# A change to a kernel

A Trainium2 kernel in raw Bass. Each change is traced through the code before it is run; then its result is given, and at the end why.

## The inputs

From the reference program:

~~~python
D_MODEL = 1024
BATCH = 1
SEQ = 512
DEPTH = 1
CHUNK = 64
POOL_WIDTH = D_MODEL // 2
POOL_GROUPS = 4
POOL_GROUP_DIM = POOL_WIDTH // POOL_GROUPS
POOL_WINDOWS = (2, 4, 8, 16)
CONV_WIDTH = D_MODEL // 2
CONV_K = 31
D_FF = 4 * D_MODEL
IN_COLS = POOL_WIDTH + 2 * CONV_WIDTH + 2 * D_MODEL
EPS = 1e-6
NSA_HEADS = 8
NSA_KV_GROUPS = 2
NSA_HPG = NSA_HEADS // NSA_KV_GROUPS
NSA_HEAD_DIM = 64
N_NSA_BRANCH = 3
CMP_LEN = 32
CMP_STRIDE = 16
CMP_HIDDEN = 128
SLC_LEN = 64
SLC_TOPK = 16
WINDOW = 512
Q_BLOCK = 128
FORCE_SCORE = 1.0e4
GLA_HEADS = 4
GLA_DK = 64
GLA_DV = 128
GLA_GATE_RANK = 16
GLA_GATE_TAU = 16.0
GLA_CHUNK = 64
ROPE_THETA = 500000.0
ROPE_DIM = NSA_HEAD_DIM // 4
D_FF_2 = (8 * D_MODEL + 3 * 256 - 1) // (3 * 256) * 256
NEG_INF = -1e30
NSA_Q_COLS = NSA_HEADS * NSA_HEAD_DIM
NSA_KV_COLS = N_NSA_BRANCH * 2 * NSA_KV_GROUPS * NSA_HEAD_DIM
NSA_GATE_COLS = NSA_HEADS * N_NSA_BRANCH
GLA_QK_COLS = GLA_HEADS * GLA_DK
GLA_V_COLS = GLA_HEADS * GLA_DV
def setup_inputs(seed=0):
    out = dict(first_inputs(seed))
    for name, value in second_inputs(seed + 1).items():
        if name != "x":
            out[name + "_2"] = value
    return out
def setup_inputs(seed=0):
    import zlib
    import numpy as np
    out = dict(_drawn_inputs(seed))
    spreads = {}
    factors = {'conv_b': 2.851,
     'conv_ln_b': 5.95,
     'norm_mix_2': 6.48,
     'cmp_pe_k_2': 8.0,
     'cmp_pe_v_2': 38.038,
     'cmp_k_w1_2': 3.97,
     'cmp_k_w2_2': 4.038,
     'gla_gate_b_2': 5.708,
     'gla_norm_2': 8.0,
     'norm_ffn_2': 17.057}
    for name, (base, spread) in spreads.items():
        noise = np.random.default_rng([zlib.crc32(name.encode()), seed]).standard_normal(out[name].shape)
        drawn = base * np.exp(spread * noise) if base else spread * noise
        out[name] = jnp.asarray(drawn.astype(out[name].dtype))
    for name, factor in factors.items():
        out[name] = (out[name] * factor).astype(out[name].dtype)
    return out
~~~

## The kernel

This version passes the check below. Parts that the changes do not touch are left out, as marked.

~~~python
import numpy as np
import concourse.bass as bass
from concourse import mybir
from contextlib import ExitStack
P = 128
T = 512
D = 1024
KT = D // P
TT = T // P
POOL_G = 4
CONV_K = 31
CONV_C = 512
CC = CONV_C // P
EPS = 1e-6
SLAB = 256
HEADS, HD = 8, 64
# ... lines 17 to 22 left out
C2_Q, C2_KV, C2_GATE, C2_QG, C2_KG, C2_VG, C2_LR, C2_RG, C2_MG = 0, 512, 1280, 1304, 1560, 1816, 2328, 2344, 2856
# ... lines 24 to 36 left out
    def inc(self, ins):
        self.n += 1
        ins.then_inc(self.sem, 1)
    def wait(self, eng, back=0):
        eng.wait_ge(self.sem, self.n - back + self.extra)
    def enter(self, i, per):
        self.extra, self.start, self.per = i * per, self.n, per
    def leave(self, times):
        assert self.n - self.start == self.per, (self.n - self.start, self.per)
        self.n, self.extra = self.start + self.per * times, 0
# ... lines 47 to 57 left out
    for base in (0, HD):
# ... lines 59 to 78 left out
def build(nc, a, out):
    f32, f32r, bf16 = mybir.dt.float32, mybir.dt.float32r, mybir.dt.bfloat16
    ALU, ACT, AX = mybir.AluOpType, mybir.ActivationFunctionType, mybir.AxisListType
    ADD, SUB, MUL, MAX = ALU.add, ALU.subtract, ALU.mult, ALU.max
    def at(name, shape, dt, kb):
        return nc.alloc_sbuf_tensor_at(name, [P] + shape, dt, offset=16512 + int(kb * KB))
    def f(ap):
# ... lines 86 to 94 stand in the diff
    PV, CW = at("param_cols", [P], f32, CB + 2), at("conv_cols", [P], f32, CB + 2.5)
# ... lines 96 to 104 left out
    SB = 105
    SQ = [at(f"sq{i}", [T], f32, SB + 2 * i) for i in range(2)]
    HS = [at(f"h_now{i}", [T], f32, SB + 4 + 2 * i) for i in range(2)]
# ... lines 108 to 119 left out
    UP = [at(f"u_padded{i}", [16 + T], f32, R1 + (72.5, 84.5)[i]) for i in range(2)]
# ... lines 121 to 129 left out
    G = [nc.alloc_psum_tensor(f"gemm{i}", [P, T], f32) for i in range(4)]
    M = [nc.alloc_psum_tensor(f"misc{i}", [P, T], f32) for i in range(4)]
    ctx = ExitStack()
    sems = {}
    def S(name):
# ... lines 135 to 141 stand in the diff
            [("up0", 4, 2), ("up1", 4, 2), ("down0", 4, 2), ("up2", 4, 2), ("down1", 4, 2), ("up3", 4, 2),
# ... lines 143 to 145 left out
        PH[name] = (s_at, n, b_at, bps)
        s_at, b_at = s_at + n, b_at + n * bps
    N_SLABS = s_at
    BLOCKS_BEFORE = []
# ... lines 150 to 159 stand in the diff
        return ap.rearrange("(k p) c -> p k c", p=P)
    w_in, w_po, w_co, w_o = (tiles(a[n][0]) for n in ("w_in", "w_pool_out", "w_conv_out", "w_o"))
    w_up, w_down = tiles(a["w_up"][0]), tiles(a["w_down"][0])
    ds = bass.ds
    block = ctx.enter_context(nc.Block())
    CONST_DMAS = 5
    ONEB, GTH, GATES = at("one", [1], f32, CB + 8), at("gate_tanh_small", [TT, 24], f32, CB + 8.125), at("gates", [TT, 24], f32, CB + 8.5)
# ... lines 167 to 183 left out
    QR, QT = at("q_raw", [4, T], f32, R1 + 66), at("q_rope", [4, T], f32, R1 + 32)
    KR, VT = at("k_rope", [2, T], f32, R1 + 74), at("v_tokens", [2, TT, P], f32, R1 + 78)
    RAWC = at("kv_cmp_raw", [2, T], f32, R1 + 82)
    COS, SIN = at("cos", [T], f32, SB + 8), at("sin", [T], f32, R1 + 86)
    OBHI, OBLO = at("ob_hi", [4, T], f32r, R1 + 40), at("ob_lo", [4, T], f32r, R1 + 48)
# ... lines 189 to 205 left out
    FS = at("o_factor", [HEADS], f32, R1 + 86.875)
    OAHI, OALO = at("oa_hi", [4, T], f32r, R1 + 66), at("oa_lo", [4, T], f32r, R1 + 32)
    FG = [at(f"ffn_now{i}", [T], f32, R1 + 82 + 2 * i) for i in range(2)]
    OTK = at("out_tokens", [TT, D], f32, R1)
    read = [S(f"misc_read{i}") for i in range(4)]
    H2, F2 = 7 * KT, 4 * KT
    @block.sync
# ... lines 213 to 244 stand in the diff
            if ch:
                run(f"down{ch - 1}", w_down, k0=KT * (ch - 1))
# ... lines 247 to 277 stand in the diff
        gate_up("fup2", 2048)
        run("fdown1", w_d, k0=KT)
# ... lines 280 to 284 left out
        sp.wait_ge(S("stored"), 16 * KT)
# ... lines 286 to 313 stand in the diff
            for k in range(KT):
                pe.wait_ge(S("hhi_ready"), hi_base + k + 1)
                for b in range(blocks):
                    for w in (WHI, WLO):
                        nc.tensor.matmul(G[(m + b) % 4][:], w[par][:, k, P * b:P * b + P], HHI[:, k, :],
                                         start=k == 0 and w is WHI, stop=False)
            for b in range(blocks):
                for k in range(KT):
                    pe.wait_ge(S("hlo_ready"), lo_base + k + 1)
                    mm = nc.tensor.matmul(G[(m + b) % 4][:], WHI[par][:, k, P * b:P * b + P], HLO[:, k, :],
# ... lines 324 to 343 stand in the diff
                    pe.wait_ge(ready_sem, base + k + 1)
                x = src[:, k, :] if src is not None else SQ[k % 2][:]
# ... lines 346 to 376 left out
        def half_depth(name, j, hi, lo):
            s0, _, b0, _ = PH[name]
            pe.wait_ge(S("lo_done"), s0 + j + 1)
            for b in range(4):
                m = b0 + 4 * j + b
# ... lines 382 to 388 stand in the diff
        pe.wait_ge(S("conv_done"), CC)
        mean_of_tiles(512, CC, M[0], None, 0, S("ln_mean"), src=CV)
# ... lines 391 to 409 left out
        misc = [Count(x) for x in read]
# ... lines 411 to 416 left out
# ... lines 417 to 423 stand in the diff
# ... lines 424 to 445 left out
        def level(l):
# ... lines 447 to 450 left out
            for hd in range(GLA_H):
                bank, pp = take(hd), GLA_DK * (hd % 2)
# ... lines 453 to 456 left out
        def half(j, b):
            s = s0 + j
# ... lines 459 to 465 stand in the diff
# ... lines 466 to 533 left out
        bank = take(0)
# ... lines 535 to 538 left out
        bank = take(1)
# ... lines 540 to 556 left out
        for t in range(TT):
            bank = take(t // 2) if t % 2 == 0 else bank
# ... lines 559 to 562 left out
        for t in range(TT):
            if t % 2 == 0:
                misc[t // 2].wait(pe)
            bank = take((2 + t) % 4)
# ... lines 567 to 569 left out
        sM, _, mM, _ = PH["merge_a"]
# ... lines 571 to 583 stand in the diff
        def scores(step, g):
            t, q = step // 4, step % 4
            bank, w = take(g), t * P
# ... lines 587 to 591 left out
        def transpose_probs(step, g):
            t, q = step // 4, step % 4
            misc[g].wait(pe)
            bank = take(2)
# ... lines 596 to 598 left out
        def values(i, step, g):
            t, q = step // 4, step % 4
# ... lines 601 to 613 stand in the diff
            gate_matmuls(i, 0, 12)
            done = [12 + 72 * n // (8 * TT) for n in range(8 * TT + 1)]
            for step in range(4 * TT):
# ... lines 617 to 626 left out
# ... lines 627 to 634 stand in the diff
            for t in range(TT):
                mm = nc.tensor.transpose(bank[:, t * P:(t + 1) * P], OA[:, t, k * P:(k + 1) * P], IDENT[:])
            mm.then_inc(S("oa_T"), 1)
# ... lines 638 to 651 stand in the diff
        run("fup0", h(HHI), h(HLO), new_h=(5 * KT, H2 + 2 * KT))
        run("fup1", h(HHI), h(HLO))
# ... lines 654 to 658 left out
        for k in range(KT):
# ... lines 660 to 662 left out
            bank = M[k % 4]
# ... lines 664 to 667 left out
    def _(act):
        for dst, src in [(IDENT[:], a["c_ident"]), (ROWS_T[0:N_ROWS, :], a["rows"]),
                         (CROWS_T[0:CONV_K * CC, :], a["conv_w"][0].rearrange("k (c p) -> (k c) p", p=P))]:
            act.dma_start(dst, src).then_inc(S("rows_loaded"), 16)
        for dst, src in [(RECIP[:], a["c_recip"].rearrange("p (g n) -> p g n", n=16)),
# ... lines 673 to 675 left out
# ... lines 676 to 687 stand in the diff
# ... lines 688 to 695 left out
        def h_hi(base):
            for k in range(KT):
                act.wait_ge(S("hs_ready"), base + k + 1)
                nc.scalar.activation(HHI[:, k, :], HN[:, k, :], ACT.Copy).then_inc(S("hhi_ready"), 1)
        def run(name, evacuate, lo_slab=0, slabs=None):
# ... lines 701 to 711 stand in the diff
# ... lines 712 to 715 left out
        root.inc(nc.scalar.activation(ROOT4[:], SUM4[:], ACT.Sqrt, scale=1.0 / D, bias=EPSB[:]))
# ... lines 717 to 736 stand in the diff
                if g >= 2:
                    act.wait_ge(S("pooled_ready"), g - 1)
# ... lines 739 to 765 stand in the diff
# ... lines 766 to 768 left out
            if c >= 1:
                act.wait_ge(S("silu_ready"), c)
# ... lines 771 to 791 stand in the diff
                nc.scalar.activation(Y[:, j + 4 * i, :], G[m % 4][:], ACT.Copy).then_inc(S("y_ready"), 1)
# ... lines 793 to 832 left out
# ... lines 833 to 843 stand in the diff
            copy_out(m0 + 1 + j, QG[:, j, :], scale=GLA_DK ** -0.5)
# ... lines 845 to 964 left out
        sM, _, mM, _ = PH["merge_a"]
# ... lines 966 to 972 stand in the diff
                A_(GT[:, bl + 4 * i, :], G[m % 4][:], ACT.Tanh, scale=0.5).then_inc(evac[m % 4], 1)
            for step in range(4 * TT):
                t, q = step // 4, step % 4
                w = (t + 1) * P
                for g in range(2):
                    act.wait_ge(S("neg_ready"), 2 * step + g + 1 + 32 * i)
                    act.wait_ge(S("probs_T_full"), 2 * step + 1 + g + 32 * i)
# ... lines 980 to 986 stand in the diff
            A_(KNOW[:], KR[:, 1, :], ACT.Copy).then_inc(S("keys_moved"), 1)
            a_out(3)
# ... lines 989 to 995 stand in the diff
                act.wait_ge(S("sq_added"), base + max(j, 1) + 4 * i)
                A_(SQ[j % 2][:], XT[:, j + 4 * i, :], ACT.Square).then_inc(S("ysq_ready"), 1)
# ... lines 998 to 1000 left out
# ... lines 1001 to 1011 stand in the diff
# ... lines 1012 to 1019 left out
# ... lines 1020 to 1029 stand in the diff
            A_(OTK[:, :, k * P:(k + 1) * P], M[k % 4][:].rearrange("p (t d) -> p t d", d=P), ACT.Copy).then_inc(S("out_ready"), 1)
    @block.vector
    def _(dve):
        V = nc.vector
        V.memset(EPSB[:], EPS).then_inc(S("eps_ready"), 1)
        for n in (128, 512):
            V.memset(INV[n][:], 1.0 / n)
# ... lines 1037 to 1045 stand in the diff
            dve.wait_ge(S("root_ready"), root_at)
# ... lines 1047 to 1050 left out
        def h_lo(base, gain, hi_base=None):
# ... lines 1052 to 1067 left out
        def run(name, evacuate, lo_slab=0, slabs=None):
# ... lines 1069 to 1079 stand in the diff
        for k in range(4, KT):
# ... lines 1081 to 1084 left out
        step.inc(V.reciprocal(ROOT4[:], ROOT4[:]))
# ... lines 1086 to 1092 stand in the diff
        dve.wait_ge(S("cols_ready"), 2)
        for k in range(4):
# ... lines 1095 to 1101 stand in the diff
        V.tensor_copy(CMPMB[:], CMPM32[:]).then_inc(S("masks_ready"), 1)
        tap_at, taps_done = [0] * CC, [0] * CC
        def weave(n, *channels):
            while n and any(taps_done[c] < CONV_K for c in channels):
                for c in channels:
# ... lines 1107 to 1113 left out
                    else:
                        dve.wait_ge(S("vector_step"), tap_at[c])
                        ins = V.scalar_tensor_tensor(y, x, w, y, MUL, ADD)
# ... lines 1117 to 1126 left out
        def pooled(g):
# ... lines 1128 to 1134 left out
            V.tensor_tensor(PLD[:, g, 0:16], TMP16[:], u[:, 16:32], SUB).then_inc(S("pooled_ready"), 1)
# ... lines 1136 to 1178 stand in the diff
            gt = GT[:, k + KT * side, :]
# ... lines 1180 to 1186 stand in the diff
        for c in range(CC):
            step.inc(V.tensor_tensor(CV[:, c, :], CV[:, c, :], RSTD[:], MUL))
# ... lines 1189 to 1199 left out
                gated("pool_out", 5 + c // 2, 0)
# ... lines 1201 to 1207 stand in the diff
        for k in range(KT):
# ... lines 1209 to 1224 stand in the diff
                            gt = GT[:, k + 4 * i + KT * side, :]
                            V.scalar_tensor_tensor(gt, gt, 1.0, G[m % 4][:], ADD, MUL).then_inc(evac[m % 4], 1)
# ... lines 1227 to 1262 left out
        invert(6, (S("y_scaled"), 2 * KT))
# ... lines 1264 to 1273 stand in the diff
        dve.wait_ge(S("masks_small"), 1)
# ... lines 1275 to 1408 left out
        for t in range(TT):
            dve.wait_ge(S("cmp_out_full"), t + 1)
# ... lines 1411 to 1418 stand in the diff
                step.inc(V.reduce_max(NM[q % 2][:, g:g + 1], M[g][:, 0:(s // 4 + 1) * P], AX.X))
# ... lines 1420 to 1423 left out
            for s in range(4 * TT):
# ... lines 1425 to 1431 left out
                    continue
# ... lines 1433 to 1447 stand in the diff
            x = XT[:, j + 4 * i, :]
            V.tensor_tensor(x, x, G[m % 4][:], ADD).then_inc(evac[m % 4], 1)
# ... lines 1450 to 1452 left out
# ... lines 1453 to 1463 stand in the diff
                            V.scalar_tensor_tensor(HS[b][:], SQ[b][:], 1.0, G[m % 4][:], ADD, MUL).then_inc(evac[m % 4], 1)
# ... lines 1465 to 1477 left out
# ... lines 1478 to 1487 stand in the diff
                dve.wait_ge(S("out_T"), k - 1)
            V.scalar_tensor_tensor(HS[k % 2][:], XT[:, k, :], col("norm_final_2", k), RSTD[:], MUL, MUL).then_inc(S("hs_ready"), 1)
    @block.gpsimd
    def _(pool):
        Q = nc.gpsimd
        Q.memset(VP[:, :, 0:30], 0.0).then_inc(S("pads_ready"), 1)
        gstep = Count(S("gpsimd_step"))
        def window_sum(g):
            pool.wait_ge(*evac_at(2 * CC + g))
            src = UP[g % 2]
            for l in range(g + 1):
                sh, lo = 1 << l, (2 << l) - 1
# ... lines 1500 to 1504 left out
                ins = Q.tensor_tensor(dst[:, lo:16 + T], src[:, lo:16 + T], src[:, lo - sh:16 + T - sh], ADD)
# ... lines 1506 to 1509 left out
                src = dst
        pool.wait_ge(S("hlo_ready"), KT)
        for i in range(2):
            Q.memset(UP[i][:, 0:16], 0.0).then_inc(S("pads_ready"), 1)
        for g in range(POOL_G):
# ... lines 1515 to 1521 stand in the diff
                    pool.wait_ge(*evac_at(m - 1, i, 8))
                    pool.wait_ge(S("hlo_ready"), lo_base + k - 1 + 4 * i)
                    Q.tensor_tensor(HS[k % 2][:], GT[:, k + 4 * i, :], GT[:, KT + k + 4 * i, :], ADD).then_inc(S("merged_ready"), 1)
# ... lines 1525 to 1529 left out
            Q.tensor_tensor(HS[k % 2][:], GT[:, k, :], GT[:, KT + k, :], ADD).then_inc(S("merged_ready"), 1)
# ... lines 1531 to 1537 left out
        b0 = PH["wo"][2]
# ... lines 1539 to 1576 left out
# ... lines 1577 to 1589 stand in the diff
# ... lines 1590 to 1609 left out
~~~

## The check

Each version is built for the chip and then run in the instruction-level simulator with its race detector on. The run must end, and the outputs must be finite and agree with the reference within bounds. A version can fail by a data race, a semaphore race, a deadlock, NaN or inf, wrong values, a read of memory that it has not written, or a refusal by the build. The simulator fills memory that was never written with NaN and refuses most reads of bytes that still belong to an earlier tile.

## Change 1, to the kernel above

~~~diff
--- before.py
+++ after.py
@@ -86,9 +86,10 @@
         return ap.bitcast(f32)
     XT = at("x_T", [KT, T], f32, 0)
     HHI, HLO = at("h_hi", [KT, T], f32r, 16), at("h_lo", [KT, T], f32r, 32)
-    RAW = [at(f"w_raw{i}", [KT, SLAB], f32, 48 + 8 * i) for i in range(2)]
-    WHI = [at(f"w_hi{i}", [KT, SLAB], f32r, 64 + 8 * i) for i in range(2)]
-    WLO = [at(f"w_lo{i}", [KT, SLAB], f32r, 80 + 8 * i) for i in range(2)]
+    RING = 3
+    RAW = [at(f"w_raw{i}", [KT, SLAB], f32, 48 + 8 * i) for i in range(RING)]
+    WLO = [at(f"w_lo{i}", [KT, SLAB], f32r, 48 + 8 * i) for i in range(RING)]
+    WHI = [at(f"w_hi{i}", [KT, SLAB], f32r, 72 + 8 * i) for i in range(RING)]
     CB = 96
     IDENT = at("ident", [P], f32, CB)
     INV = {n: at(f"inv{n}", [P], f32, CB + 0.5 * (1 + j)) for j, n in enumerate((1024, 512, 128))}
@@ -135,7 +136,7 @@
         if name not in sems:
             sems[name] = ctx.enter_context(nc.semaphore(name))
         return sems[name]
-    raw_ready = [S("raw_ready0"), S("raw_ready1")]
+    raw_ready = [S(f"raw_ready{i}") for i in range(RING)]
     evac = [S(f"evacuated{i}") for i in range(4)]
     PH, s_at, b_at = {}, 0, 0
     for name, n, bps in [("in", 14, 2), ("pool_out", 2, 4), ("conv_out", 2, 4), ("wo", 4, 2)] + \
@@ -150,10 +151,17 @@
     for s0, n, b0, bps in PH.values():
         BLOCKS_BEFORE += [b0 + j * bps for j in range(n)]
     BLOCKS_BEFORE.append(b_at)
+    PIECES = [4 if PH["nsa"][0] + 3 <= s < PH["nsa"][0] + 5 else 2 for s in range(N_SLABS)]
+    def raw_full(s):
+        return raw_ready[s % RING], 16 * sum(PIECES[s % RING:s + 1:RING])
     def wide(t):
         return t[:].rearrange("p k c -> p (k c)").rearrange("p (k c) -> p k c", c=2 * SLAB)
     def evac_at(m, i=0, per=0):
         return evac[m % 4], m // 4 + 2 + i * (per // 4)
+    def part(t, s):
+        if s == PH["small"][0]:
+            return t[:, :, 0:P]
+        return t[:, 0:6, :] if s >= PH["fdown2"][0] else t[:]
     def col(name, j=0, h=False):
         return PV[:, ROW0[name] + j:ROW0[name] + j + 1]
     def tiles(ap):
@@ -213,32 +221,32 @@
     def _(sp):
         for t in range(TT):
             sp.dma_start(XTOK[:, t, :], a["x"][0, t * P:(t + 1) * P, :]).then_inc(S(f"x_loaded{t}"), 16)
-        def load(s, par, pieces, first=False):
-            if not first:
-                sp.wait_ge(S("lo_done"), s - 1)
+        def load(s, pieces):
+            assert len(pieces) == PIECES[s]
+            if s >= RING:
+                sp.wait_ge(S("block_full"), BLOCKS_BEFORE[s - RING + 1])
             for dst, src in pieces:
-                sp.dma_start(dst, src).then_inc(raw_ready[par], 16)
-        def halves(par, w, k0, c0, kts=KT):
-            h = kts // 2
-            return [(RAW[par][:, 0:h, :], w[:, k0:k0 + h, ds(c0, SLAB)]),
-                    (RAW[par][:, h:kts, :], w[:, k0 + h:k0 + kts, ds(c0, SLAB)])]
+                sp.dma_start(dst, src).then_inc(raw_ready[s % RING], 16)
+        def halves(s, w, k0, c0, kts=KT):
+            h, raw = kts // 2, RAW[s % RING]
+            return [(raw[:, 0:h, :], w[:, k0:k0 + h, c0:c0 + SLAB]),
+                    (raw[:, h:kts, :], w[:, k0 + h:k0 + kts, c0:c0 + SLAB])]
         def run(name, w, k0=0, c0=0, kts=KT):
             s0, n = PH[name][0:2]
-            with sp.Fori(0, n // 2) as i:
-                for j in range(2):
-                    load(s0 + j + 2 * i, (s0 + j) % 2, halves((s0 + j) % 2, w, k0, c0 + SLAB * j + 2 * SLAB * i, kts))
+            for j in range(n):
+                load(s0 + j, halves(s0 + j, w, k0, c0 + SLAB * j, kts))
         for c in range(CC):
-            par = c % 2
-            load(c, par, [(RAW[par][:, :, 0:P], w_in[:, :, 512 + c * P:512 + (c + 1) * P]),
-                          (RAW[par][:, :, P:SLAB], w_in[:, :, 1024 + c * P:1024 + (c + 1) * P])], first=c < 2)
-        for j in range(2):
-            load(4 + j, j, halves(j, w_in, 0, SLAB * j))
-        with sp.Fori(0, 4) as i:
-            for j in range(2):
-                load(6 + j + 2 * i, j, halves(j, w_in, 0, 1536 + SLAB * j + 2 * SLAB * i))
+            raw = RAW[c % RING]
+            load(c, [(raw[:, :, 0:P], w_in[:, :, 512 + c * P:512 + (c + 1) * P]),
+                     (raw[:, :, P:SLAB], w_in[:, :, 1024 + c * P:1024 + (c + 1) * P])])
+        for j in range(2):
+            load(4 + j, halves(4 + j, w_in, 0, SLAB * j))
+        for j in range(8):
+            load(6 + j, halves(6 + j, w_in, 0, 1536 + SLAB * j))
         for name, w in (("pool_out", w_po), ("conv_out", w_co)):
             for j in range(2):
-                load(PH[name][0] + j, j, [(wide(RAW[j])[:, k:k + 2, :], w[:, k:k + 2, 2 * SLAB * j:2 * SLAB * (j + 1)]) for k in (0, 2)])
+                s = PH[name][0] + j
+                load(s, [(wide(RAW[s % RING])[:, k:k + 2, :], w[:, k:k + 2, 2 * SLAB * j:2 * SLAB * (j + 1)]) for k in (0, 2)])
         run("wo", w_o)
         for ch in range(4):
             run(f"up{ch}", w_up, c0=1024 * ch)
@@ -247,31 +255,32 @@
         run("down3", w_down, k0=KT * 3)
         w_2 = tiles(a["w_in_2"][0])
         s0 = PH["small"][0]
-        load(s0, 0, [(RAW[0][:, :, 0:32], w_2[:, :, C2_LR:C2_LR + 32]),
-                     (RAW[0][:, :, 32:P], w_2[:, :, C2_GATE:C2_GATE + 96])])
+        raw = RAW[s0 % RING]
+        load(s0, [(raw[:, :, 0:32], w_2[:, :, C2_LR:C2_LR + 32]),
+                  (raw[:, :, 32:P], w_2[:, :, C2_GATE:C2_GATE + 96])])
         for j, c0 in enumerate((C2_QG, C2_KG, C2_VG, C2_VG + SLAB, C2_RG, C2_RG + SLAB,
                                 C2_KV, C2_KV + SLAB, C2_KV + 2 * SLAB)):
-            load(s0 + 1 + j, (1 + j) % 2, halves((1 + j) % 2, w_2, 0, c0))
-        for j in range(2):
-            par = j % 2
-            load(s0 + 10 + j, par, [(RAW[par][:, :, :].rearrange("p k (b g d) -> p k b g d", b=2, g=2)[:, :, b, g, :],
-                                     w_2[:, :, g * 4 * HD + (2 * j + b) * HD:g * 4 * HD + (2 * j + b + 1) * HD])
-                                    for b in range(2) for g in range(2)])
+            load(s0 + 1 + j, halves(s0 + 1 + j, w_2, 0, c0))
+        for j in range(2):
+            raw = RAW[(s0 + 10 + j) % RING]
+            load(s0 + 10 + j, [(raw[:, :, :].rearrange("p k (b g d) -> p k b g d", b=2, g=2)[:, :, b, g, :],
+                                w_2[:, :, g * 4 * HD + (2 * j + b) * HD:g * 4 * HD + (2 * j + b + 1) * HD])
+                               for b in range(2) for g in range(2)])
         run("merge_b", w_2, c0=C2_MG + D)
         run("merge_a", w_2, c0=C2_MG)
         w_ua, w_ub = tiles(a["w_up_nsa_2"][0]), tiles(a["w_up_gla_2"][0])
         s0 = PH["branch2"][0]
-        with sp.Fori(0, 2) as i:
-            for j in range(2):
-                load(s0 + j + 2 * i, j, [(RAW[j][:, 0:4, :], w_ua[:, :, ds(SLAB * j + 2 * SLAB * i, SLAB)]),
-                                         (RAW[j][:, 4:8, :], w_ub[:, :, ds(SLAB * j + 2 * SLAB * i, SLAB)])])
+        for j in range(4):
+            raw = RAW[(s0 + j) % RING]
+            load(s0 + j, [(raw[:, 0:4, :], w_ua[:, :, SLAB * j:SLAB * (j + 1)]),
+                          (raw[:, 4:8, :], w_ub[:, :, SLAB * j:SLAB * (j + 1)])])
         run("wout", tiles(a["w_out_2"][0]))
         w_g, w_u, w_d = (tiles(a[n][0]) for n in ("w_ffn_gate_2", "w_ffn_up_2", "w_ffn_down_2"))
         def gate_up(name, c0):
             s0, n = PH[name][0:2]
-            with sp.Fori(0, n // 2) as i:
+            for i in range(n // 2):
                 for j, w in enumerate((w_g, w_u)):
-                    load(s0 + j + 2 * i, (s0 + j) % 2, halves((s0 + j) % 2, w, 0, c0 + SLAB * i))
+                    load(s0 + j + 2 * i, halves(s0 + j + 2 * i, w, 0, c0 + SLAB * i))
         gate_up("fup0", 0)
         gate_up("fup1", 1024)
         run("fdown0", w_d)
@@ -286,28 +295,27 @@
     @block.tensor
     def _(pe):
         squares = Count(S("sq_used"))
-        def gemm(bank, free, par, kts, col0, hi, lo, ready=None):
-            pe.wait_ge(*free)
-            first = True
+        def gemm(s, m, kts, col0, hi, lo, ready=None):
+            pe.wait_ge(evac[m % 4], m // 4 + 1)
+            bank, first = G[m % 4], True
             for n, kt in enumerate(kts):
                 if ready:
                     ready(n)
                 for w, x in ((WHI, hi), (WHI, lo), (WLO, hi)):
                     last = n == len(kts) - 1 and w is WLO
-                    mm = nc.tensor.matmul(bank[:], w[par][:, kt, col0:col0 + P], x(n), start=first, stop=last)
+                    mm = nc.tensor.matmul(bank[:], w[s % RING][:, kt, col0:col0 + P], x(n), start=first, stop=last)
                     first = False
             mm.then_inc(S("block_full"), 1)
-        def slab(s, par, m, i, per, hi, lo, kts=range(KT), ready=None, blocks=2):
+        def slab(s, hi, lo, kts=range(KT), ready=None):
             pe.wait_ge(S("lo_done"), s + 1)
-            for b in range(blocks):
-                gemm(G[(m + b) % 4], (evac[(m + b) % 4], (m + b) // 4 + 1 + i * (per // 4)), par, kts, P * b, hi, lo,
-                     ready if b == 0 else None)
+            for b in range(2):
+                gemm(s, BLOCKS_BEFORE[s] + b, kts, P * b, hi, lo, ready if b == 0 else None)
         def h(t):
             return lambda n: t[:, n, :]
         def h_ready(base):
             return lambda n: pe.wait_ge(S("hlo_ready"), base + n + 1)
         def first_slab(s, blocks, hi_base, lo_base):
-            par, m = s % 2, BLOCKS_BEFORE[s]
+            par, m = s % RING, BLOCKS_BEFORE[s]
             pe.wait_ge(S("lo_done"), s + 1)
             for b in range(blocks):
                 pe.wait_ge(evac[(m + b) % 4], (m + b) // 4 + 1)
@@ -324,20 +332,13 @@
                                           start=False, stop=k == KT - 1)
                 mm.then_inc(S("block_full"), 1)
         def run(name, hi, lo, kts=range(KT), ready=None, lo_slab=0, slabs=None, new_h=None):
-            s0, n, b0, bps = PH[name]
+            s0, n, _, _ = PH[name]
             n = slabs or n
-            s0, b0 = s0 + lo_slab, b0 + lo_slab * bps
-            if new_h:
-                first_slab(s0, 2, *new_h)
-                slab(s0 + 1, (s0 + 1) % 2, b0 + bps, 0, 0, hi, lo, kts)
-                s0, b0, n = s0 + 2, b0 + 2 * bps, n - 2
-            if n == 2:
-                for j in range(2):
-                    slab(s0 + j, (s0 + j) % 2, b0 + j * bps, 0, 0, hi, lo, kts, ready)
-                return
-            with pe.Fori(0, n // 2) as i:
-                for j in range(2):
-                    slab(s0 + j + 2 * i, (s0 + j) % 2, b0 + j * bps, i, 2 * bps, hi, lo, kts, ready)
+            for s in range(s0 + lo_slab, s0 + lo_slab + n):
+                if new_h and s == s0 + lo_slab:
+                    first_slab(s, 2, *new_h)
+                else:
+                    slab(s, hi, lo, kts, ready)
         def mean_of_tiles(width, count, bank, ready_sem, base, done_sem, src=None):
             for k in range(count):
                 if ready_sem:
@@ -382,7 +383,7 @@
                 pe.wait_ge(evac[m % 4], m // 4 + 1)
                 for k in range(4):
                     for n, (w, x) in enumerate(((WHI, hi), (WHI, lo), (WLO, hi))):
-                        mm = nc.tensor.matmul(G[m % 4][:], wide(w[j])[:, k, P * b:P * b + P], x[:, k, :],
+                        mm = nc.tensor.matmul(G[m % 4][:], wide(w[(s0 + j) % RING])[:, k, P * b:P * b + P], x[:, k, :],
                                               start=k == 0 and n == 0, stop=k == 3 and n == 2)
                 mm.then_inc(S("block_full"), 1)
         pe.wait_ge(S("pool_lo_ready"), POOL_G)
@@ -417,7 +418,7 @@
         s0, _, m0, _ = PH["small"]
         def plain(j):
             s = s0 + j
-            slab(s, s % 2, BLOCKS_BEFORE[s], 0, 0, h(HHI), h(HLO))
+            slab(s, h(HHI), h(HLO))
         first_slab(s0, 1, 3 * KT, hlo)
         plain(1)
         pe.wait_ge(*evac_at(m0))
@@ -459,7 +460,7 @@
             m = BLOCKS_BEFORE[s] + b
             if b == 0:
                 pe.wait_ge(S("lo_done"), s + 1)
-            gemm(G[m % 4], (evac[m % 4], m // 4 + 1), s % 2, range(KT), P * b, h(HHI), h(HLO))
+            gemm(s, m, range(KT), P * b, h(HHI), h(HLO))
         def v_branch(i):
             pe.wait_ge(*evac_at(BLOCKS_BEFORE[s0 + 7] + 3 + 2 * i))
             to_tokens(VS[i], take(0), "vb_T")
@@ -571,13 +572,13 @@
         def gate_matmuls(i, first, count):
             for x in range(first, first + count):
                 bl, kt, n = x // 24, x % 24 // 3, x % 3
-                m = mM + bl
+                m, s = mM + bl + 4 * i, sM + bl // 2 + 2 * i
                 if x % 48 == 0:
-                    pe.wait_ge(S("lo_done"), sM + bl // 2 + 1 + 2 * i)
+                    pe.wait_ge(S("lo_done"), s + 1)
                 if x % 24 == 0:
-                    pe.wait_ge(evac[m % 4], m // 4 + 1 + i)
+                    pe.wait_ge(evac[m % 4], m // 4 + 1)
                 w, y = ((WHI, HHI), (WHI, HLO), (WLO, HHI))[n]
-                mm = nc.tensor.matmul(G[m % 4][:], w[bl // 2][:, kt, P * (bl % 2):P * (bl % 2) + P], y[:, kt, :],
+                mm = nc.tensor.matmul(G[m % 4][:], w[s % RING][:, kt, P * (bl % 2):P * (bl % 2) + P], y[:, kt, :],
                                       start=x % 24 == 0, stop=x % 24 == 23)
                 if x % 24 == 23:
                     mm.then_inc(S("block_full"), 1)
@@ -601,13 +602,10 @@
             hd = 4 * g + q
             for kb in range(t + 1):
                 mm = nc.tensor.matmul(M[3][:, hd * HD:(hd + 1) * HD], PT[g][:, kb * P:(kb + 1) * P],
-                                      VT[:, ds(i, 1), kb, g * 64:g * 64 + 64][:, 0, :], start=kb == 0, stop=kb == t)
+                                      VT[:, i, kb, g * 64:g * 64 + 64], start=kb == 0, stop=kb == t)
             mm.then_inc(S("pv_done"), 1)
         pe.wait_ge(S("ropes_ready"), 6)
-        with pe.Fori(0, 2) as i:
-            per = (16, 16, 32, 4)
-            for b in range(4):
-                misc[b].enter(i, per[b])
+        for i in range(2):
             pe.wait_ge(S("keys_moved"), i + 1)
             for g in range(2):
                 scores(0, g)
@@ -627,8 +625,6 @@
                 misc[2].wait(pe)
                 values(i, step, 1)
             gate_matmuls(i, 84, 12)
-            for b in range(4):
-                misc[b].leave(2)
         pe.wait_ge(S("oa_added"), 2 * TT + 1)
         for k in range(4):
             bank = take(k)
@@ -638,14 +634,11 @@
         s0, _, b0, _ = PH["branch2"]
         for k in range(4):
             misc[k].wait(pe)
-        with pe.Fori(0, 2) as i:
-            for j in range(2):
-                pe.wait_ge(S("lo_done"), s0 + j + 1 + 2 * i)
-                for b in range(4):
-                    hi, lo = ((OAHI, OALO), (OBHI, OBLO))[b % 2]
-                    m = b0 + 4 * j + b
-                    gemm(G[m % 4], (evac[m % 4], m // 4 + 1 + 2 * i), j, range(4 * (b % 2), 4 * (b % 2) + 4),
-                         P * (b // 2), h(hi), h(lo))
+        for j in range(4):
+            pe.wait_ge(S("lo_done"), s0 + j + 1)
+            for b in range(4):
+                hi, lo = ((OAHI, OALO), (OBHI, OBLO))[b % 2]
+                gemm(s0 + j, b0 + 4 * j + b, range(4 * (b % 2), 4 * (b % 2) + 4), P * (b // 2), h(hi), h(lo))
         run("wout", h(HHI), h(HLO), ready=h_ready(H2 + KT))
         mean_of_sum(2, (S("ysq_ready"), 2 * KT))
         fbase = H2 + 3 * KT
@@ -676,12 +669,10 @@
             act.dma_start(dst, src).then_inc(S("consts_loaded"), 16)
         act.dma_start(POOLW[:], a["pool_w"][0].rearrange("g c d -> c g d")).then_inc(S("pool_w_loaded"), 16)
         root = Count(S("root_ready"))
-        def split_hi(s, par, i=0, kts=KT):
-            act.wait_ge(raw_ready[par], 32 * (s // 2 + 1 + i) + (32 if s >= PH["nsa"][0] + 3 else 0))
-            if s >= 2:
-                per = BLOCKS_BEFORE[s] - BLOCKS_BEFORE[s - 1]
-                act.wait_ge(S("block_full"), BLOCKS_BEFORE[s - 1] + 2 * per * i)
-            nc.scalar.activation(WHI[par][:, 0:kts, :], RAW[par][:, 0:kts, :], ACT.Copy).then_inc(S("hi_done"), 1)
+        def split_hi(s):
+            if s < N_SLABS:
+                act.wait_ge(*raw_full(s))
+                nc.scalar.activation(part(WHI[s % RING], s), part(RAW[s % RING], s), ACT.Copy).then_inc(S("hi_done"), 1)
         def full(m, i=0, per=0):
             act.wait_ge(S("block_full"), m + 1 + i * per)
         def squares(used, x_base):
@@ -701,11 +692,12 @@
             s0, n, b0, bps = PH[name]
             n = slabs or n
             s0, b0 = s0 + lo_slab, b0 + lo_slab * bps
-            with act.Fori(0, n // 2) as i:
+            for i in range(n // 2):
                 for j in range(2):
-                    split_hi(s0 + j + 1, (s0 + j + 1) % 2, i)
                     for b in range(bps):
                         evacuate(bps * j + b, b0 + bps * j + b, i)
+                        if b == 0:
+                            split_hi(s0 + 2 * i + j + 2)
         act.wait_ge(S("eps_ready"), 1)
         for t in range(TT):
             act.wait_ge(S(f"x_loaded{t}"), 16)
@@ -717,20 +709,20 @@
         for k in range(4):
             act.wait_ge(S("x_transposed"), k + 1)
             nc.scalar.activation(XT[:, k, :], G[k][:], ACT.Copy).then_inc(evac[k], 1)
-        split_hi(0, 0)
+        split_hi(0)
         h_hi(0)
         def merge_gate(j, m, i):
             full(m, i, 4)
             nc.scalar.activation(GT[:, j + (m - j - 12) + 4 * i, :], G[m % 4][:], ACT.Tanh, scale=0.5).then_inc(evac[m % 4], 1)
         for c in range(CC):
-            split_hi(c + 1, (c + 1) % 2)
+            split_hi(c + 1)
             m = 2 * c + 1
             full(m)
             if c >= 2:
                 act.wait_ge(*evac_at(m - 5))
             nc.scalar.activation(SG[c % 2][:], G[m % 4][:], ACT.Tanh, scale=0.5).then_inc(evac[m % 4], 1)
         for j in range(2):
-            split_hi(CC + j + 1, (CC + j + 1) % 2)
+            split_hi(CC + j + 1)
             for b in range(2):
                 g, m = 2 * j + b, 2 * (CC + j) + b
                 full(m)
@@ -739,27 +731,27 @@
                 elif g == 0:
                     act.wait_ge(S("pads_ready"), 3)
                 nc.scalar.activation(UP[g % 2][:, 16:16 + T], G[m % 4][:], ACT.Copy).then_inc(evac[m % 4], 1)
+        split_hi(7)
         run("in", merge_gate, lo_slab=6, slabs=4)
         def last_gates(s):
             for m in (2 * s, 2 * s + 1):
                 full(m)
                 nc.scalar.activation(GT[:, m - 12, :], G[m % 4][:], ACT.Tanh, scale=0.5).then_inc(evac[m % 4], 1)
-        split_hi(11, 1)
         last_gates(10)
-        split_hi(12, 0)
+        split_hi(12)
         last_gates(11)
         for g in range(POOL_G):
             act.wait_ge(S("mixed"), g + 1)
             nc.scalar.activation(PHI[:, g, :], M[g][:], ACT.Copy, scale=col("pool_scale", g)).then_inc(S("pool_hi_ready"), 1)
-        split_hi(13, 1)
+        split_hi(13)
         last_gates(12)
-        split_hi(14, 0)
+        split_hi(14)
         last_gates(13)
-        split_hi(15, 1)
+        split_hi(15)
         for c in range(CC):
             act.wait_ge(S("centred"), c + 1)
             nc.scalar.activation(PLD[:, c, :], CV[:, c, :], ACT.Square).then_inc(S("lsq_ready"), 1)
-        split_hi(16, 0)
+        split_hi(16)
         take_root(M[1], S("ln_var"), 1)
         for c in range(CC):
             act.wait_ge(S("ln_ready"), c + 1)
@@ -771,21 +763,12 @@
                 nc.scalar.activation(CHI[:, c - 1, :], CV[:, c - 1, :], ACT.Copy, scale=0.5).then_inc(S("chi_ready"), 1)
         act.wait_ge(S("silu_ready"), CC)
         nc.scalar.activation(CHI[:, CC - 1, :], CV[:, CC - 1, :], ACT.Copy, scale=0.5).then_inc(S("chi_ready"), 1)
-        split_hi(17, 1)
-        def merged_hi(name, base, scale):
-            s0, n, b0, bps = PH[name]
-            with act.Fori(0, n // 2) as i:
-                for j in range(2):
-                    split_hi(s0 + j + 1, (s0 + j + 1) % 2, i)
-                    for q in range(2):
-                        k = 2 * j + q
-                        act.wait_ge(S("merged_ready"), base + k + 1 + 4 * i)
-                        nc.scalar.activation(HHI[:, k + 4 * i, :], HS[k % 2][:], ACT.Copy, scale=scale).then_inc(S("hhi_ready"), 1)
+        split_hi(17)
         for k in range(KT):
             act.wait_ge(S("merged_ready"), k + 1)
             nc.scalar.activation(HHI[:, k, :], HS[k % 2][:], ACT.Copy, scale=0.5).then_inc(S("hhi_ready"), 1)
-            if k == 3:
-                split_hi(18, 0)
+            if k in (3, 6):
+                split_hi(18 + k // 6)
         def copy_square(name):
             def evacuate(j, m, i):
                 full(m, i, 4)
@@ -833,11 +816,10 @@
         s0, _, m0, _ = PH["small"]
         A_, same = nc.scalar.activation, Count(S("scalar_step"))
         def split(j):
-            split_hi(s0 + j, (s0 + j) % 2)
+            split_hi(s0 + j)
         def copy_out(m, dst, func=ACT.Copy, **kw):
             full(m)
             A_(dst, G[m % 4][:], func, **kw).then_inc(evac[m % 4], 1)
-        split(1)
         copy_out(m0, SMALL[:])
         split(2)
         for j in range(2):
@@ -966,7 +948,7 @@
         act.wait_ge(S("ropes_ready"), 2)
         act.wait_ge(S("windows_a"), 4)
         A_(KNOW[:], KR[:, 0, :], ACT.Copy).then_inc(S("keys_moved"), 1)
-        with act.Fori(0, 2) as i:
+        for i in range(2):
             def a_out(bl):
                 m = mM + bl
                 full(m, i, 4)
@@ -980,7 +962,7 @@
                     A_(PB[q % 2][:, g, 0:w], M[g][:, 0:w], ACT.Exp, bias=NG[q % 2][:, g:g + 1],
                        accum_out=SUM[t % 2][:, 4 * g + q:4 * g + q + 1]).then_inc(read[g], 1)
                 if q == 0 and t % 2 == 0:
-                    split_hi(sM + t // 2 + 1, (sM + t // 2 + 1) % 2, i)
+                    split_hi(sM + t // 2 + 1 + 2 * i)
                 if q == 2 and t:
                     a_out(t - 1)
             act.wait_ge(S("keys_moved"), 1 + i)
@@ -989,7 +971,13 @@
         for k in range(4):
             act.wait_ge(S("oa_T"), k + 1)
             A_(OAHI[:, k, :], M[k][:], ACT.Copy).then_inc(S("oa_hi_ready"), 1)
-        merged_hi("branch2", KT, 0.5)
+        s0 = PH["branch2"][0]
+        split_hi(s0 + 1)
+        for k in range(KT):
+            act.wait_ge(S("merged_ready"), KT + k + 1)
+            A_(HHI[:, k, :], HS[k % 2][:], ACT.Copy, scale=0.5).then_inc(S("hhi_ready"), 1)
+            if k % 2 == 0:
+                split_hi(s0 + k // 2 + 2)
         def x_square(base):
             def evacuate(j, m, i):
                 act.wait_ge(*evac_at(m, i, 4))
@@ -1001,11 +989,12 @@
         h_hi(3 * KT)
         def gate_up(name, ch):
             s0, n, b0, _ = PH[name]
-            with act.Fori(0, n // 2) as i:
+            for i in range(n // 2):
                 for j in range(2):
-                    split_hi(s0 + j + 1, (s0 + j + 1) % 2, i)
                     for b in range(2):
                         m = b0 + 2 * j + b
+                        if b == 1:
+                            split_hi(s0 + 2 * i + j + 2)
                         if j == 0:
                             full(m, i, 4)
                             A_(SQ[b][:], G[m % 4][:], ACT.Tanh, scale=0.5).then_inc(S("ffn_tanh"), 1)
@@ -1020,10 +1009,10 @@
         s0, _, b0, _ = PH["fdown2"]
         last = x_square(3 * KT)
         for j in range(4):
-            if j < 3:
-                split_hi(s0 + j + 1, (s0 + j + 1) % 2)
             for b in range(2):
                 last(2 * j + b, b0 + 2 * j + b, 0)
+                if b == 0:
+                    split_hi(s0 + j + 2)
         take_root(M[0], S("mean_ready"), 7)
         for k in range(KT):
             act.wait_ge(S("out_T"), k + 1)
@@ -1037,9 +1026,10 @@
         V.memset(INV[1024][:], 1.0 / 1024).then_inc(S("inv_ready"), 1)
         rstd = Count(S("rstd_ready"))
         step = Count(S("vector_step"))
-        def split_lo(s, par, i=0, kts=KT):
-            dve.wait_ge(S("hi_done"), s + 1 + 2 * i)
-            V.tensor_tensor(WLO[par][:, 0:kts, :], RAW[par][:, 0:kts, :], f(WHI[par][:, 0:kts, :]), SUB).then_inc(S("lo_done"), 1)
+        def split_lo(s):
+            if s < N_SLABS:
+                dve.wait_ge(S("hi_done"), s + 1)
+                V.tensor_tensor(part(WLO[s % RING], s), part(RAW[s % RING], s), f(part(WHI[s % RING], s)), SUB).then_inc(S("lo_done"), 1)
         def full(m, i=0, per=0):
             dve.wait_ge(S("block_full"), m + 1 + i * per)
         def invert(root_at, used=None):
@@ -1069,11 +1059,12 @@
             s0, n, b0, bps = PH[name]
             n = slabs or n
             s0, b0 = s0 + lo_slab, b0 + lo_slab * bps
-            with dve.Fori(0, n // 2) as i:
+            for i in range(n // 2):
                 for j in range(2):
-                    split_lo(s0 + j + 1, (s0 + j + 1) % 2, i)
                     for b in range(bps):
                         evacuate(bps * j + b, b0 + bps * j + b, i)
+                        if b == 0:
+                            split_lo(s0 + 2 * i + j + 2)
         dve.wait_ge(S("rows_transposed"), 2)
         V.tensor_copy(PV[:, 0:N_ROWS], M[1][:, 0:N_ROWS]).then_inc(S("cols_ready"), 1)
         V.tensor_scalar(CW[:, 0:CONV_K * CC], M[2][:, 0:CONV_K * CC], 0.5, None, MUL).then_inc(S("cols_ready"), 1)
@@ -1086,7 +1077,7 @@
         step.wait(dve)
         V.scalar_tensor_tensor(DIAG[:], IDENT[:].unsqueeze(1).broadcast_to([P, TT, P]), float(D),
                                ROOT4[:].unsqueeze(2).broadcast_to([P, TT, P]), MUL, MUL).then_inc(S("diagonals_ready"), 1)
-        split_lo(0, 0)
+        split_lo(0)
         dve.wait_ge(S("mean_ready"), 1)
         rstd.inc(V.tensor_copy(RSTD[:], M[0][:]))
         rstd.wait(dve)
@@ -1095,7 +1086,7 @@
             dve.wait_ge(evac[k], 1)
         dve.wait_ge(S("x_upper"), 4)
         h_lo(0, "norm_mix_pre")
-        split_lo(1, 1)
+        split_lo(1)
         dve.wait_ge(S("consts_loaded"), CONST_DMAS * 16)
         V.tensor_copy(IDENTB[:], IDENT[:])
         V.tensor_copy(CAUSB[:], CAUS32[:])
@@ -1136,43 +1127,43 @@
         dve.wait_ge(S("pads_ready"), 3)
         glu(0)
         weave(2, 0)
-        split_lo(2, 0)
+        split_lo(2)
         weave(7, 0)
         glu(1)
         weave(2, 0, 1)
-        split_lo(3, 1)
+        split_lo(3)
         weave(10, 0, 1)
         glu(2)
         weave(2, 0, 1)
-        split_lo(4, 0)
+        split_lo(4)
         weave(10, 0, 1)
         glu(3)
         weave(2, 0, 1)
-        split_lo(5, 1)
+        split_lo(5)
         weave(10, 0, 1)
         pooled(0)
-        split_lo(6, 0)
+        split_lo(6)
         weave(4, 0, 1)
         pooled(1)
         weave(4, 0, 1)
-        split_lo(7, 1)
+        split_lo(7)
         pooled(2)
         weave(6, 1, 2)
         pooled(3)
-        split_lo(8, 0)
+        split_lo(8)
         for s in range(9, 14):
             weave(11, 1, 2, 3)
-            split_lo(s, s % 2)
+            split_lo(s)
         weave(CC * CONV_K, 1, 2, 3)
         for g in range(POOL_G):
             dve.wait_ge(S("pool_hi_ready"), g + 1)
             V.scalar_tensor_tensor(PLO[:, g, :], M[g][:], col("pool_scale", g), f(PHI[:, g, :]), MUL, SUB).then_inc(S("pool_lo_ready"), 1)
-        split_lo(14, 0)
+        split_lo(14)
         dve.wait_ge(S("conv_done"), CC)
         dve.wait_ge(S("ln_mean"), 1)
         for c in range(CC):
             V.tensor_tensor(CV[:, c, :], CV[:, c, :], M[0][:], SUB).then_inc(S("centred"), 1)
-        split_lo(15, 1)
+        split_lo(15)
         def gated(name, k, side):
             m = PH[name][2] + k
             full(m)
@@ -1180,7 +1171,7 @@
             V.scalar_tensor_tensor(gt, gt, 1.0, G[m % 4][:], ADD, MUL).then_inc(evac[m % 4], 1)
         for k in range(4):
             gated("pool_out", k, 0)
-        split_lo(16, 0)
+        split_lo(16)
         invert(2, (S("hs_ready"), KT))
         dve.wait_ge(S("centred"), CC)
         dve.wait_ge(S("lsq_ready"), CC)
@@ -1201,7 +1192,7 @@
         dve.wait_ge(S("chi_ready"), CC)
         V.scalar_tensor_tensor(CLO[:, CC - 1, :], CV[:, CC - 1, :], 0.5, f(CHI[:, CC - 1, :]), MUL, SUB).then_inc(S("clo_ready"), 1)
         gated("pool_out", 7, 0)
-        split_lo(17, 1)
+        split_lo(17)
         def merged_lo(k):
             dve.wait_ge(S("hhi_ready"), KT + k + 1)
             V.scalar_tensor_tensor(HLO[:, k, :], HS[k % 2][:], 0.5, f(HHI[:, k, :]), MUL, SUB).then_inc(S("hlo_ready"), 1)
@@ -1209,16 +1200,17 @@
             gated("conv_out", k, 1)
             if k:
                 merged_lo(k - 1)
-            if k == 4:
-                split_lo(18, 0)
+            if k in (4, 6):
+                split_lo(18 + k // 6)
         merged_lo(KT - 1)
         def merge(name, hi_base, scale):
             s0, n, b0, bps = PH[name]
-            with dve.Fori(0, n // 2) as i:
+            for i in range(n // 2):
                 for j in range(2):
-                    split_lo(s0 + j + 1, (s0 + j + 1) % 2, i)
                     for q in range(2):
                         k = 2 * j + q
+                        if q:
+                            split_lo(s0 + 2 * i + j + 2)
                         for side in range(2):
                             m = b0 + 4 * j + 2 * q + side
                             full(m, i, 8)
@@ -1264,10 +1256,9 @@
         h_lo(7 * KT, "norm_mix_2", 3 * KT)
         s0, _, m0, _ = PH["small"]
         def split(j):
-            split_lo(s0 + j, (s0 + j) % 2)
+            split_lo(s0 + j)
         def chunks(ap, n=P):
             return ap.rearrange("p (c n) -> p c n", n=n)
-        split(1)
         split(2)
         dve.wait_ge(read[1], 1)
         V.tensor_scalar(GATES[:], GTH[:], 0.5, 0.5, MUL, ADD).then_inc(S("gates_ready"), 1)
@@ -1411,8 +1402,7 @@
             b = (2 + t) % 4
             V.tensor_tensor(chunks(OA[:, t, :], HD), chunks(M[b][:], HD),
                             FC[:, 8 * t:8 * t + 8].unsqueeze(2).broadcast_to([P, HEADS, HD]), MUL).then_inc(read[b], 1)
-        with dve.Fori(0, 2) as i:
-            step.enter(i, 2 * 16 + 2 * TT)
+        for i in range(2):
             def row_max(s, g):
                 q = s % 4
                 dve.wait_ge(S("scores_full"), 2 * s + g + 1 + 32 * i)
@@ -1433,15 +1423,16 @@
                 dve.wait_ge(S("pv_done"), 8 * (t + 1) + 32 * i)
                 step.inc(V.reciprocal(FS[:], SUM[t % 2][:]))
                 step.wait(dve)
-                step.inc(V.tensor_tensor(FS[:], FS[:], GATES[:, t, ds(1 + i, HEADS, step=3)], MUL))
+                step.inc(V.tensor_tensor(FS[:], FS[:], GATES[:, t, 1 + i:24:3], MUL))
                 step.wait(dve)
                 dve.wait_ge(S("oa_added"), t + 1 + 4 * i)
                 V.tensor_tensor(chunks(OTMP[:], HD), chunks(M[3][:], HD),
                                 FS[:].unsqueeze(2).broadcast_to([P, HEADS, HD]), MUL).then_inc(read[3], 1)
-            step.leave(2)
         for k in range(4):
             dve.wait_ge(S("oa_hi_ready"), k + 1)
             V.tensor_tensor(OALO[:, k, :], M[k][:], f(OAHI[:, k, :]), SUB).then_inc(read[k], 1)
+        dve.wait_ge(S("lo_done"), PH["branch2"][0] + 1)
+        split_lo(PH["branch2"][0] + 1)
         merge("branch2", 4 * KT, 0.5)
         def add_to_x(j, m, i):
             full(m, i, 4)
@@ -1453,11 +1444,12 @@
         fbase = H2 + 3 * KT
         def gate_up(name, ch):
             s0, n, b0, _ = PH[name]
-            with dve.Fori(0, n // 2) as i:
+            for i in range(n // 2):
                 for j in range(2):
-                    split_lo(s0 + j + 1, (s0 + j + 1) % 2, i)
                     for b in range(2):
                         m = b0 + 2 * j + b
+                        if b == 1:
+                            split_lo(s0 + 2 * i + j + 2)
                         if j == 0:
                             dve.wait_ge(S("ffn_tanh"), KT * ch + b + 1 + 2 * i)
                             dve.wait_ge(*evac_at(m - 2, i, 4))
@@ -1478,10 +1470,10 @@
         run("fdown1", add_to_x)
         s0, _, b0, _ = PH["fdown2"]
         for j in range(4):
-            if j < 3:
-                split_lo(s0 + j + 1, (s0 + j + 1) % 2)
             for b in range(2):
                 add_to_x(2 * j + b, b0 + 2 * j + b, 0)
+                if b == 0:
+                    split_lo(s0 + j + 2)
         invert(8, (S("hs_ready"), 4 * KT))
         for k in range(KT):
             if k >= 2:
@@ -1515,7 +1507,7 @@
             window_sum(g)
         def merge_sum(name, base, lo_base):
             s0, n, b0, bps = PH[name]
-            with pool.Fori(0, n // 2) as i:
+            for i in range(n // 2):
                 for k in range(4):
                     m = b0 + 2 * k + 1
                     pool.wait_ge(*evac_at(m, i, 8))
@@ -1577,13 +1569,13 @@
         Q.memset(VBD[:], 0.0).then_inc(S("blocks_zero"), 1)
         Q.memset(OTMP[:], 0.0).then_inc(S("oa_added"), 1)
         sM = PH["merge_a"][0]
-        with pool.Fori(0, 2) as i:
+        for i in range(2):
             for t in range(TT):
                 if t % 2 == 0:
-                    s = sM + t // 2 + 1
-                    pool.wait_ge(S("hi_done"), s + 1 + 2 * i)
-                    pool.wait_ge(S("lo_done"), s + 2 * i)
-                    Q.tensor_tensor(WLO[s % 2][:], RAW[s % 2][:], f(WHI[s % 2][:]), SUB).then_inc(S("lo_done"), 1)
+                    s = sM + t // 2 + 1 + 2 * i
+                    pool.wait_ge(S("hi_done"), s + 1)
+                    pool.wait_ge(S("lo_done"), s)
+                    Q.tensor_tensor(WLO[s % RING][:], RAW[s % RING][:], f(WHI[s % RING][:]), SUB).then_inc(S("lo_done"), 1)
                 pool.wait_ge(read[3], 17 + t + 1 + 4 * i)
                 Q.tensor_tensor(OA[:, t, :], OA[:, t, :], OTMP[:], ADD).then_inc(S("oa_added"), 1)
         merge_sum("branch2", KT, H2 + KT)
~~~

### Trace

**Step 1: the hunks.**
1. RAW and WLO share three 8 KB slots at 48 KB; WHI has three at 72 KB.
2. `raw_ready` becomes three semaphores; `PIECES`, `raw_full` and `part` are new.
3. Sync: loads are unrolled, use slot `s % RING`, and wait on `block_full` instead of `lo_done`.
4. PE: `gemm`, `slab`, `first_slab`, `run`, `half_depth`, `half`, `gate_matmuls`, branch2 and the attention loop are re-indexed and unrolled.
5. ACT: `split_hi(s)` loses its `block_full` wait. Runs split `s+2` after their first block. `split_hi(7)` and slab 19 are added; `split(1)` and `merged_hi` go.
6. DVE: the same for `split_lo`, plus a `lo_done` wait before branch2. `step.enter/leave` go.
7. Pool: loops unrolled, `WLO[s % RING]`.

**Step 2: space.** One slot is KT·SLAB·4 = 8·256·4 = 8192 bytes. RAW/WLO fill 48..72 KB and WHI 72..96 KB, and `CB = 96`. The old map also filled 48..96, so the outer extent is unchanged. Placements of left-out names such as `XTOK` are not printed; nothing is concluded from them.

**Step 3: can the load overwrite low parts that PE still reads?** `load(s)` waits for `block_full >= BLOCKS_BEFORE[s - RING + 1]`.
- For s=3 that is BLOCKS_BEFORE[1] = 2, both blocks of slab 0, the last user of slot 0.
- For s=18 it is BLOCKS_BEFORE[16], all of slab 15.

The increment rides on each block's last matmul, and the Trainium skill's TensorE page has MATMULs complete in program order. Slot reuse is therefore ordered. Loads 0, 1 and 2 have no earlier slab user.

**Step 4: RAW and WLO as one storage.** ACT reads RAW(s) and increments `hi_done`. DVE waits `hi_done >= s + 1`, then subtracts with output and first input at identical addresses, element for element. PE waits `lo_done >= s + 1`. No one reads RAW(s) after that, so the alias holds.

**Step 5: WHI without the `block_full` wait.** `split_hi(s)` overwrites WHI(s-3). Its `raw_full(s)` wait needs load s, which waited for slab s-3's blocks. PE's reads, and DVE's read through `lo_done`, precede those blocks. The removed wait is covered through the DMA.

**Step 6: `raw_ready` counts.** For s=5, `PIECES[2:6:3]` has two entries of 2, giving 64: two slabs of two DMAs at 16. Could slab s+3's DMA fill slab s's wait? Load s+3 needs slab s's matmuls, which need `hi_done`, after the wait passed. Four-piece slabs are nsa+3 and nsa+4. The old `+32 if s >= PH["nsa"][0] + 3` agrees with `s0 + 10 + j` loading four pieces, and the assert repeats it. Every DMA is counted in full 16s.

**Step 7: is each slab split once and in order on ACT?** 0; the CC loop gives 1..4; then 5, 6; then 7. `run("in")` with s0=6 gives 8, 9, 10, 11. Then 12..17 singly. The merge loop gives k=3 → 18 and k=6 → 18+1 = 19. wo starts at 14+2+2 = 18, and its run gives 20..23. up0 (22..25) gives 24..27. A four-slab run ends with the next phase's first two, so down3 ends at small+1, which is why `split(1)` goes. Singles after `split(2)` are left out.

**Step 8: the end of the chain.** merge_a: `sM + t // 2 + 1 + 2 * i` gives sM+1..sM+4, the last being branch2[0]. ACT then does `split_hi(s0 + 1)`, and k=0,2,4,6 give s0+2..s0+5, so wout+1 is ready. wout, fup0, fup1, fdown0, fup2 (six slabs) and fdown1 keep the lead of two. fdown2's j=0,1 give its slabs 2 and 3; j=2,3 stop at `s < N_SLABS`. DVE's list matches, with merge_a done by Pool.

**Step 9: `lo_done` has two producers.** Could DVE's branch2+1 increment stand in for Pool's branch2+0? The new `dve.wait_ge(S("lo_done"), PH["branch2"][0] + 1)` needs Pool's last split, and Pool waits `lo_done >= s` each time. Closed by that line.

**Step 10: deadlock.** In a run, split s+2 needs load s+2, hence slab s-1 complete; an engine that evacuates the first block of slab s has already seen it.
- Start: `split_hi(7)` follows g=3, which needs `pooled_ready >= 2`. DVE issues `pooled(1)` before `split_lo(7)`.
- Slab 19: ACT needs `merged_ready` 7. DVE has issued `gated("conv_out", 6, 1)` and `merged_lo(5)` first.
- branch2: DVE splits s0+2 after evacuating k=0, whose merge lets ACT reach that split.
- merge_a: sM+3 needs slab sM, finished by `gate_matmuls` of i=0.
- gate_up: both engines split between b=0 and b=1.

No cycle appears.

**Step 11: `part`.** The small slab loads columns 0:32 and 32:128, and `first_slab(s0, 1, ...)` reads 0:P. D_FF_2 = 11·256 = 2816 is 22 k tiles; fdown2 follows 16, leaving 6, and `part` takes 0:6. Unwritten columns are not touched. Its run lines are left out.

**Step 12: PE indices.** branch2's old m//4+1+2i with j in 0..1 equals m//4+1 with j in 0..3, since i adds 8 blocks. gate_matmuls' m+4i adds one to m//4, as the old `+ i`. `gemm` keeps `x(n)` counted from 0 and `w[..., kt]` absolute. `half_depth` uses `(s0 + j) % RING`, the slot its loads use.

**Step 13: unrolled counters.** `leave(2)` set n to start+2·per; two unrolled passes add the same. `1 + i:24:3` has 8 entries for i=0 (1..22) and for i=1 (2..23), matching HEADS. `VT[:, i, kb, ...]` drops the same dimension as before.

**Step 14: did other code lean on the removed wait?** A split of s once implied slab s-2 complete, now only s-3. Visible HHI writers wait on `merged_ready` or `hs_ready`, and evacuations wait `full(m)`, so they carry their own order. Left-out phases with aliased R1 buffers cannot be checked.

**Step 15: weighing.** No fault follows from the printed lines. The riskiest access is the DMA into RAW[s % 3] over WLO of slab s-3, closed by `sp.wait_ge(S("block_full"), BLOCKS_BEFORE[s - RING + 1])`. The two-producer `lo_done` is closed by its added wait. The forecast is a pass; the remaining doubt lies in the unseen aliases and the unseen middle splits.

Verdict before the run: it passes the check (chance of passing: 82 in 100).

### Result

The version passed the check. It also gave the right result on a Trainium2 chip.

## Why change 1 passed

A near version read memory that it had not written, or went out of bounds:

~~~text
RuntimeError: Attempt to read data for sbuf tensor w_raw0_52 (id: 9) accessed memory that's potentially conflicting with
  - w_lo0_55 (line 84, 
~~~

From that version to this one:

~~~diff
--- before.py
+++ after.py
@@ -159,4 +159,8 @@
     def evac_at(m, i=0, per=0):
         return evac[m % 4], m // 4 + 2 + i * (per // 4)
+    def part(t, s):
+        if s == PH["small"][0]:
+            return t[:, :, 0:P]
+        return t[:, 0:6, :] if s >= PH["fdown2"][0] else t[:]
     def col(name, j=0, h=False):
         return PV[:, ROW0[name] + j:ROW0[name] + j + 1]
@@ -669,5 +673,5 @@
             if s < N_SLABS:
                 act.wait_ge(*raw_full(s))
-                nc.scalar.activation(WHI[s % RING][:], RAW[s % RING][:], ACT.Copy).then_inc(S("hi_done"), 1)
+                nc.scalar.activation(part(WHI[s % RING], s), part(RAW[s % RING], s), ACT.Copy).then_inc(S("hi_done"), 1)
         def full(m, i=0, per=0):
             act.wait_ge(S("block_full"), m + 1 + i * per)
@@ -1026,5 +1030,5 @@
             if s < N_SLABS:
                 dve.wait_ge(S("hi_done"), s + 1)
-                V.tensor_tensor(WLO[s % RING][:], RAW[s % RING][:], f(WHI[s % RING][:]), SUB).then_inc(S("lo_done"), 1)
+                V.tensor_tensor(part(WLO[s % RING], s), part(RAW[s % RING], s), f(part(WHI[s % RING], s)), SUB).then_inc(S("lo_done"), 1)
         def full(m, i=0, per=0):
             dve.wait_ge(S("block_full"), m + 1 + i * per)
~~~

The place most likely to break is the new alias: `RAW` and `WLO` both sit at `48 + 8 * i`. A split may read only bytes that this slab's DMAs have just rewritten as `RAW`; anything else in the slot still belongs to the `WLO` of an earlier slab. Full slabs are rewritten whole. Two kinds are not: the small slab loads columns 0:32 and 32:P of 256, and each fdown2 slab, per the `part` line, holds 6 of 8 k tiles. `part(t, s)` trims the reads and writes in `split_hi` and `split_lo` to exactly those ranges.

The near version used `RAW[s % RING][:]` in both. Its message names a read of `w_raw0_52` that conflicts with `w_lo0_55`, the stale low part in slot 0. The two versions differ only in `part`, so the refused read is a whole-slot read of a partly loaded slab; the message names neither the slab nor the instruction, and that it was ACT's copy, which comes first, is inferred. The rule comes from the check and the message: most reads of bytes that another tensor wrote last are refused.

Slot reuse itself is held by `sp.wait_ge(S("block_full"), BLOCKS_BEFORE[s - RING + 1])`: the increment sits on a block's last matmul, and the TensorE page has MATMULs complete in program order. The chip run also gave the right result.

The trace in hindsight. The forecast was right. Steps 3 to 5 close the slot reuse, and step 11 reaches the partial slabs that broke the near version: columns 0:P, and 22 - 16 = 6 k tiles. Step 11 closes on "Unwritten columns are not touched" and does not tie this to the alias; step 15 leaves `part` out of its riskiest access. Step 14's count holds: the old wait on `BLOCKS_BEFORE[s - 1]` covered all blocks before slab s-1, so slab s-2 was complete, and the new load wait on `BLOCKS_BEFORE[s - 2]` covers slab s-3. Steps 2, 7, 11 and 14 rested partly on left-out lines; the pass settles their doubts about aliases and middle splits for the simulator, and the chip run gave the right result.

To carry over. When two tensors are laid over the same slot of a ring, check for every slab that loads only part of the slot that each whole-slot read is cut to the bytes just loaded, besides checking the wait that frees the slot.
